# A change to a kernel

A Trainium2 kernel in raw Bass. Each change is traced through the code before it is run; then its result is given, and at the end why.

## The inputs

From the reference program:

~~~python
D_MODEL = 1024
BATCH = 1
SEQ = 256
DEPTH = 2
DEC_BATCH = 8
DEC_SEQ = 1
PAST_LEN = 256
PAGE_SIZE = 128
N_A_LAYERS = DEPTH // 2
N_B_LAYERS = DEPTH - N_A_LAYERS
N_DENSE = (DEPTH + 1) // 2
N_MOE = DEPTH // 2
GLA_HEADS = 4
GLA_KEY_DIM = D_MODEL // 2
GLA_VAL_DIM = D_MODEL
GLA_DK = GLA_KEY_DIM // GLA_HEADS
GLA_DV = GLA_VAL_DIM // GLA_HEADS
GLA_GATE_RANK = 16
GLA_GATE_NORM = 16.0
GLA_CHUNK = 64
GLA_IN_DIM = 2 * GLA_KEY_DIM + 2 * GLA_VAL_DIM + GLA_GATE_RANK
SB_HEADS = 16
SB_HEAD_DIM = D_MODEL // SB_HEADS
SB_QBLOCK = 128
SB_BIAS_INIT = -7.0
D_FF = 2816
N_EXPERTS = 8
TOP_K = 2
D_FF_EXPERT = 3584
EPS = 1e-6
kernel_name = "yoco_gla_stickbreaking_adaln_decoder_step"
~~~

The reference program's inputs, by name, type and shape:

~~~text
x_prompt: float32 [1, 256, 1024]
x_sample: float32 [8, 1, 1024]
cache_k: float32 [20, 128, 16, 64]
cache_v: float32 [20, 128, 16, 64]
state_gla: float32 [1, 8, 4, 128, 256]
page_table: int32 [8, 2]
c_prompt: float32 [1, 1024]
c_sample: float32 [8, 1024]
ada_w: float32 [2, 1024, 6144]
ada_b: float32 [2, 6144]
norm_mix: float32 [2, 1024]
norm_ffn: float32 [2, 1024]
gla_w_in: float32 [1, 1024, 3088]
gla_w_gate2: float32 [1, 16, 512]
gla_b_gate: float32 [1, 512]
gla_norm: float32 [1, 256]
gla_w_out: float32 [1, 1024, 1024]
kv_norm: float32 [1024]
kv_ada_w: float32 [1024, 2048]
kv_ada_b: float32 [2048]
kv_w: float32 [1024, 2048]
sb_w_q: float32 [1, 1024, 1024]
sb_b: float32 [1, 16]
sb_w_out: float32 [1, 1024, 1024]
ffn_w_gate_up: float32 [1, 1024, 5632]
ffn_w_down: float32 [1, 2816, 1024]
moe_w_router: float32 [1, 1024, 8]
moe_b_router: float32 [1, 8]
moe_w_gate_up: float32 [1, 8, 1024, 7168]
moe_w_down: float32 [1, 8, 3584, 1024]
final_norm: float32 [1024]
final_ada_w: float32 [1024, 2048]
final_ada_b: float32 [2048]
~~~

## The kernel

This version passes the check below. Parts that the changes do not touch are left out, as marked.

~~~python
from contextlib import ExitStack
import concourse.bass as bass
from concourse import mybir
ALU = mybir.AluOpType
ACT = mybir.ActivationFunctionType
AX = mybir.AxisListType
F32 = mybir.dt.float32
F32R = mybir.dt.float32r
U32 = mybir.dt.uint32
I32 = mybir.dt.int32
P = 128
D = 1024
KC = D // P
TP = 256
NB = 8
T = TP + NB
TT = 3
TOK = [P, P, NB]
NC9 = 1 + NB
STRIP = 32
STRIPS = P // STRIP
GH, DK, DV, C = 4, 128, 256, 64
# ... lines 23 to 25 left out
SH, SD = 16, 64
PAGES = 2
FF, FE, NE = 2816, 3584, 8
# ... lines 29 to 35 left out
RING = 3
# ... lines 37 to 39 left out
CAP = 96
ROUNDS = 3
OUT = D // (ROUNDS + 1)
# ... lines 43 to 86 left out
HALF_TILES = 4
UP_TILES = 4 * HALF_TILES
# ... lines 89 to 95 stand in the diff
SPLIT = [t for t in STREAM if t[0] not in ("k_cache", "v_cache", "ada")]
UNIT_AT = {t: 4 * n for n, t in enumerate(SPLIT)}
LATE = [UNIT_AT[kind, 0] + m for kind in ("gla_in", "gla_out", "sb_out") for m in range(AHEAD)]
NU = 4 * len(SPLIT)
# ... lines 100 to 116 left out
def build(nc, A, O, cap=CAP):
    y_prompt, y_sample, k_prompt, v_prompt, gla_prompt, k_sample, v_sample, gla_sample = O
    ctx = ExitStack()
    with ctx:
        def sb(name, shape, dt=F32):
            return ctx.enter_context(nc.sbuf_tensor(name, shape, dt))
# ... lines 123 to 127 left out
        stage = ExitStack()
# ... lines 129 to 131 left out
        stage = ExitStack()
# ... lines 133 to 141 left out
        ea = sb("ea", [P, GH, NB])
        top_i = sb("top_i", [P, TT, 8], U32)
        most = sb("most", [P, 1], I32)
        w_router = sb("w_router", [P, KC, NE])
        sb_bias = sb("sb_bias", [P, SH])
        router_bias = sb("router_bias", [P, NE])
        ident = sb("ident", [P, P])
        ones = sb("ones", [P, P])
        neg_after = sb("neg_after", [P, P])
        before = sb("before", [P, P])
# ... lines 152 to 157 stand in the diff
        tmp8 = sb("tmp8", [P, KC, NB])
        c_pad = sb("c_pad", [P, KC, STRIP])
        ada_row = sb("ada_row", [P, 2, 512])
        psum = ctx.enter_context(nc.psum_tensor("psum", [P, 8 * 512], F32))
        pb = [psum[:, i * 512:(i + 1) * 512] for i in range(8)]
        stages = ctx.enter_context(ExitStack())
        def st_sb(stage, name, shape, dt=F32):
            return stage.enter_context(nc.sbuf_tensor(name, shape, dt))
        hh = st_sb(stages, "hh", [P, KC, T], F32R)
        hl = st_sb(stages, "hl", [P, KC, T], F32R)
        stage = ExitStack()
# ... lines 169 to 171 left out
        def piece(at, shape, work=work):
# ... lines 173 to 181 left out
        crow, at = piece(0, [NC9, D])
        csilu, at = piece(at, [NC9, D])
        at = 0
        la, at = piece(at, [P, GH, T])
# ... lines 186 to 190 left out
        cum, at = piece(at, [P, 32, HALF])
        qd, at = piece(at, [P, 32, HALF])
        kd, at = piece(at, [P, 32, HALF])
        qo, at = piece(at, [P, 16, HALF])
        ko, at = piece(at, [P, 16, HALF])
        qe, at = piece(at, [P, GH, TP])
        dec, at = piece(at, [P, 16])
# ... lines 198 to 200 left out
        rT, at = piece(at, [GR, T])
        ktok, at = piece(at, [P, 2, GH * DK])
        st, at = piece(at, [P, 8, C])
# ... lines 204 to 207 left out
        k_rows, at = piece(at, [P, NB, DK])
        restart, _ = piece(at, [P, TP])
        rows_kv, at = piece(at, [P, 3 * P])
        ss_o, at = piece(at, [P, 2 * GH + 1])
# ... lines 212 to 219 left out
        stage = ExitStack()
# ... lines 221 to 225 left out
        stage = ExitStack()
        kvq = st_sb(stage, "kvq", [P, 24, T])
        work3 = st_sb(stage, "work3", [P, WORK3])
        kvtok, at = piece(0, [P, TT, 2 * D], work3)
        q_row, at = piece(at, [P, D], work3)
        q_rows = [h[:].rearrange("p k t -> p (k t)")[:, i * D:(i + 1) * D] for i in range(2)] + [q_row]
        p_buf, at = piece(at, [P, 2, 2, 384], work3)
        l_buf, at = piece(at, [P, 2, 2, 384], work3)
        zs, at = piece(at, [P, PAGES, NB, STRIP], work3)
        ls, at = piece(at, [P, PAGES, NB, SH], work3)
        own_v, at = piece(at, [P, 8, SD], work3)
        qs_tok, at = piece(at, [NB, D], work3)
        own, at = piece(at, [P, 8], work3)
        sel_own, at = piece(at, [P, STRIPS], work3)
# ... lines 240 to 242 left out
        ident_r = st_sb(stage, "ident_r", [P, P], F32R)
        sixty_fourth = st_sb(stage, "sixty_fourth", [P, P], F32R)
# ... lines 245 to 251 stand in the diff
        stage = ExitStack()
        gate_tok = st_sb(stage, "gate_tok", [P, TT, NE])
# ... lines 254 to 271 left out
        place = st_sb(over_h_tok, "place", [CAP, T])
        over_h_tok.close()
        h_tok = st_sb(stage, "h_tok", [P, TT, D])
        place_tok = ada_row[:, 0, 0:TT * CAP].rearrange("p (t c) -> p t c", t=TT)
# ... lines 276 to 278 left out
        row_gap = st_sb(stage, "row_gap", [P, TT])
# ... lines 280 to 292 stand in the diff
        routing.close()
        at = st_sb(gathered, "at", [P, FEC, CAP])
        silu_e = st_sb(gathered, "silu_e", [P, ROUNDS * 512])
        act_e = st_sb(gathered, "act_e", [P, ROUNDS * 512])
        y_e = st_sb(gathered, "y_e", [P, D])
        y_g = st_sb(gathered, "y_g", [P, D])
# ... lines 299 to 304 stand in the diff
        back.append(back[0])
# ... lines 306 to 312 left out
        def sel(b):
            return ident[0:NB, b:b + 1].to_broadcast([NB, P])
        S = {}
# ... lines 316 to 318 left out
        named("consts", "c_zero", "small_loaded", "c_loaded", "x_loaded", "vec_turned", "vec_kept",
# ... lines 320 to 333 left out
              "exps_s", "opv_done", "own_ready", "os_done_all", "os_hi", "os_lo", "logits_done",
# ... lines 335 to 341 stand in the diff
              "y_turned", "y_kept", "y_stored")
# ... lines 343 to 362 left out
        lands, count = [], [0] * RING
# ... lines 364 to 418 left out
        def rows(w, lo, n, c0=0, c1=D):
            return w[lo:lo + n * P, c0:c1].rearrange("(k p) c -> p k c", p=P)
        @block.sync
        def _(eng):
# ... lines 423 to 441 left out
            for n, (kind, i) in enumerate(STREAM):
                if (kind, i) == EARLY_TILE:
                    eng.wait_ge(S["z_done"], SH // 2)
                    to, src = load(2, 0)
                    eng.dma_start(to, src).then_inc(e_loaded[2], 16)
# ... lines 447 to 485 left out
            eng.wait_ge(S["kv_stored"], 16 * 6)
# ... lines 487 to 493 stand in the diff
                eng.dma_start(to, src).then_inc(e_loaded[j], 16)
            with eng.Fori(0, NE - 1) as it:
                for j in range(E_RING, PER_E + E_RING):
                    to, src = load(j, it)
                    value = eng.snap(it * PER_E + (j - E_RING + 1))
                    eng.wait_ge(S["tile_used"], value)
                    eng.dma_start(to, src).then_inc(e_loaded[j % E_RING], 16)
            for j in range(E_RING, PER_E):
                to, src = load(j, NE - 1)
                eng.wait_ge(S["tile_used"], (NE - 1) * PER_E + (j - E_RING + 1))
                eng.dma_start(to, src).then_inc(e_loaded[j % E_RING], 16)
        @block.gpsimd
        def _(eng):
            eng.memset(ones[:], 1.0).then_inc(S["consts"], 1)
            eng.memset(ident[:], 0.0).then_inc(S["consts"], 1)
            eng.memset(neg_ones[:], -1.0).then_inc(S["consts"], 1)
            eng.wait_ge(S["consts"], 3)
            eng.affine_select(out=ident[:], in_=ident[:], compare_op=ALU.not_equal, fill=1.0, base=0,
# ... lines 512 to 516 left out
            for lo in (0, C):
                eng.wait_ge(S["consts"], 6 + lo // C)
                eng.affine_select(out=upto[lo:lo + C, :], in_=ones[lo:lo + C, 0:C], compare_op=ALU.is_ge, fill=0.0, base=0,
                                  pattern=[[1, C]], channel_multiplier=-1).then_inc(S["consts"], 1)
            eng.wait_ge(S["consts"], 8)
            eng.memset(tiny[:], EPS)
            eng.iota(token_no[:], pattern=[[P, TT]], base=0, channel_multiplier=1, allow_small_or_imprecise_dtypes=True)
            eng.memset(restart, 1.0).then_inc(S["consts"], 1)
            eng.iota(iota[:], pattern=[[1, P]], base=0, channel_multiplier=0,
                     allow_small_or_imprecise_dtypes=True).then_inc(S["consts"], 1)
            eng.wait_ge(S["consts"], 10)
            eng.memset(restart.rearrange("p (c t) -> p c t", t=C)[:, :, 0:1], 0.0).then_inc(S["consts"], 1)
            eng.wait_ge(S["consts"], 11)
            for g in range(STRIPS):
                lo = g * STRIP
                eng.tensor_copy(of_sample[lo:lo + STRIP, :], ident[lo:lo + STRIP, lo + STRIP - NB:lo + STRIP]).then_inc(S["consts"], 1)
# ... lines 533 to 552 left out
            for b in range(NB):
                if b == S0:
                    eng.wait_ge(S["unit_used"], UNIT_AT["gla_out", 0])
# ... lines 556 to 565 left out
            eng.tensor_copy(ident_r[:], ident[:]).then_inc(S["att_consts"], 1)
# ... lines 567 to 569 left out
            for g in range(STRIPS):
                lo, at0 = g * STRIP, g % 2 * 2 + g // 2
                eng.wait_ge(S["att_consts"], 4 + 2 * g)
                eng.tensor_copy(own[lo:lo + STRIP, :],
                                ident[lo:lo + STRIP, lo + g % 2 * 8:lo + g % 2 * 8 + 8]).then_inc(S["att_consts"], 1)
                eng.wait_ge(S["att_consts"], 5 + 2 * g)
                eng.memset(sel_own[lo:lo + STRIP, at0:at0 + 1], 1.0).then_inc(S["att_consts"], 1)
# ... lines 577 to 588 left out
            for t, outs in ((0, (k_prompt, v_prompt)), (1, (k_prompt, v_prompt)), (2, (k_sample, v_sample))):
                for s, o in enumerate(outs):
                    flat = o.rearrange("b s h d -> (b s) (h d)")
                    lo = t * P if t < 2 else 0
                    eng.dma_start(flat[lo:lo + TOK[t], :],
                                  kvtok[0:TOK[t], t, s * D:(s + 1) * D]).then_inc(S["kv_stored"], 16)
# ... lines 595 to 606 stand in the diff
            with eng.If(busiest <= cap):
# ... lines 608 to 620 stand in the diff
                    eng.nop().then_inc(S["y_kept_free"], 1)
                for t in range(TT):
                    if t == 2:
                        eng.wait_ge(S["x_final"], 1)
                    for c in range(2):
                        eng.indirect_dma_start(back[t][0:TOK[t], c, :], None, expert_out,
                                               row_index(row_back, t, c)).then_inc(S[f"y_back{t}"], 16)
            with eng.Else():
                for t in range(TT):
                    eng.wait_ge(S["y_kept"], 2 * t + 2)
                    dst_y = (y_prompt[0, t * P:(t + 1) * P, :] if t < 2 else y_sample.rearrange("b s d -> (b s) d"))
                    eng.dma_start(dst_y, ytok[0:TOK[t], t, :]).then_inc(S["y_stored"], 16)
# ... lines 633 to 638 left out
        def _(eng):
# ... lines 640 to 702 left out
            eng.transpose(pb[4][:, P:P + VEC_B], h[0:VEC_B, 1, 0:P], ident[0:VEC_B, 0:VEC_B]).then_inc(S["vec_turned"], 1)
# ... lines 704 to 738 left out
            def project(kind, n_tiles, m, first=0, then=None):
                for i in range(first, n_tiles):
                    for js in ((0, 1, 2), (3,)) if i == 0 and m in (IN_FFN, IN_Q) else ((0,), (1,), (2,), (3,)):
# ... lines 742 to 744 left out
                        for k in range(KC):
# ... lines 746 to 749 left out
                            for j in js:
# ... lines 751 to 754 left out
                                if k == KC - 1:
                                    last.then_inc(S["unit_used"], 1)
# ... lines 757 to 781 left out
            def scores_o():
                eng.wait_ge(S["decayed"], 4)
                for c in range(NCH):
                    lo = c % 2 * C
                    for g in range(GH):
                        u, v = g * NCH + c, c // 2 * GH + g
                        to = pb[7][lo:lo + C, v * C:(v + 1) * C]
# ... lines 789 to 793 left out
            def turn_kv_s():
                eng.wait_ge(S["scores_kept"], 1)
                for g in range(GH):
                    to = pb[7][g * STRIP:(g + 1) * STRIP, :]
# ... lines 798 to 898 left out
            for i in range(2 * DOWN_ROWS):
                half, r = i // DOWN_ROWS, i % DOWN_ROWS
                ks = chunks_of("ffn_down", i)
                for j in range(4):
# ... lines 903 to 913 left out
                    last.then_inc(S["unit_used"], 1)
# ... lines 915 to 937 left out
            def z_products(g):
                if g >= 2:
                    eng.wait_ge(S["p_exp"], g - 1)
                to = [pb[2 * (g % 2) + a] for a in range(2)]
# ... lines 942 to 964 left out
            def values(g):
# ... lines 966 to 968 left out
                to = [pb[4][a * SD:(a + 1) * SD, 0:TP] for a in range(2)]
# ... lines 970 to 1035 left out
            def turn_h(i):
                t, a = i // 2, i % 2
                if i >= 2:
                    eng.wait_ge(S["h_tok_kept"], i - 1)
# ... lines 1040 to 1056 left out
            for t in range(TT):
                n = TOK[t]
                to = pb[5][0:n, t * NE:(t + 1) * NE]
                eng.matmul(to, before[0:n, 0:n], chosen[0:n, t, :], start=True, stop=t == 0)
                for s in range(t):
                    eng.matmul(to, ones[:, 0:n], chosen[:, s, :], start=False, stop=s == t - 1)
            for t in range(TT):
                n = TOK[t]
# ... lines 1065 to 1070 stand in the diff
                                      start=t == 0, stop=t == TT - 1)
                return last
# ... lines 1073 to 1078 stand in the diff
                for e in range(lo, hi):
                    last = find(e, pb[3])
            last.then_inc(S["rows_found"], 1)
# ... lines 1082 to 1084 left out
            with eng.If(busiest <= cap):
                eng.wait_ge(S["last_gains"], 1)
                for n, row in enumerate((mod[:, GATE[FFN1]:GATE[FFN1] + KC, 0], gain[:, FINAL, :, 0],
# ... lines 1088 to 1099 stand in the diff
                        for s in range(4):
                            last = eng.matmul(outs[r][s * STRIP:(s + 1) * STRIP, :].rearrange("p (c i) -> p c i", c=4),
                                              tokens[:, r * STRIP:(r + 1) * STRIP], pieces[:, :, s, :], start=first, stop=stop,
                                              skip_group_check=True)
                    return last
                def rounds(outs, tokens, j, k, width, first, stop, opens):
                    for r in range(ROUNDS):
                        start = first and r in opens
                        w, rest = expert_cols(j, k, r * width, width), expert_cols(j, k, ROUNDS * width, width)
                        for g in range(ROUNDS):
                            strip = slice(g * STRIP, (g + 1) * STRIP)
                            eng.matmul(outs[r][strip, :], tokens[:, strip], w, start=start, stop=stop, skip_group_check=True)
                        last = eng.matmul(outs[r][CAP:P, :], tokens[:, r * STRIP:(r + 1) * STRIP], rest, start=start, stop=stop,
                                          skip_group_check=True)
                    return last
                down_outs = [psum[:, 6 * 512 + r * OUT:6 * 512 + (r + 1) * OUT] for r in range(ROUNDS)]
                def turn_x():
                    for i in range(4):
# ... lines 1118 to 1124 stand in the diff
                def turn_place():
                    eng.wait_ge(S["rows_placed"], 6)
                    eng.wait_ge(S["once_kept"], 1)
                    for t in range(TT):
                        n = TOK[t]
                        last = eng.transpose(pb[3][0:CAP, t * P:t * P + n], place_tok[0:n, t, :], ident[0:n, 0:n])
# ... lines 1131 to 1136 left out
                def last_samples():
                    eng.wait_ge(S["y_e_kept"], NE + 1)
                    for k in range(KC):
                        last = eng.matmul(pb[5][:, k * NB:(k + 1) * NB], y_e[0:CAP, k * P:(k + 1) * P], place[:, TP:T],
                                          start=True, stop=True)
                    last.then_inc(S["back_turned"], 1)
                def last_tokens(t):
                    tokens = slice(t * P, (t + 1) * P)
                    eng.wait_ge(S["y_g_kept"], 1)
                    eng.matmul(pb[2 * t], place[:, tokens], y_g[0:CAP, 0:512], start=True, stop=True)
                    eng.wait_ge(S["y_g_kept"], 3)
# ... lines 1148 to 1160 stand in the diff
                            if tile == 0 and s == 0 and e + half >= 1:
                                eng.wait_ge(S["e_silu"], 2 * e + half)
                            if tile == 0 and s == 1 and e + half >= 1:
                                eng.wait_ge(S["gate_up_kept"], 2 * e + half)
                            if tile == 0 and s == 1 and e + half == 0:
                                eng.wait_ge(S["rows_placed"], 7)
                            expert_landed(eng, e, j)
                            width = HALVES[half][1]
                            outs = [pb[3 * s + r][:, 0:width] for r in range(ROUNDS)]
                            for n in range(2):
                                k = 2 * tile + n
                                last = up_rounds(outs, xe[:, k, :], j, n, width, k == 0, k == KC - 1)
                        else:
# ... lines 1174 to 1178 left out
                            expert_landed(eng, e, j)
                            for k in range(DOWN_CHUNKS[i]):
# ... lines 1181 to 1189 stand in the diff
                last_tokens(1)
                last_samples()
                eng.wait_ge(S["ss_s"], 1)
                eng.matmul(pb[7][:, 0:NB], ones[:], squares_s[:], start=True, stop=True).then_inc(S["sum_s"], 1)
                eng.wait_ge(S["hs_final"], 1)
                for k in range(KC):
# ... lines 1196 to 1202 stand in the diff
                    last = eng.transpose(pb[4][0:NE, t * P:t * P + n], gate_tok[0:n, t, :], ident[0:n, 0:n])
                last.then_inc(S["gateT_done"], 1)
# ... lines 1205 to 1251 left out
        def _(eng):
            steps = [0]
            def link(ins):
                steps[0] += 1
                ins.then_inc(S["act_step"], 1)
                eng.wait_ge(S["act_step"], steps[0])
            def split(m, late=False):
# ... lines 1259 to 1264 left out
                if m >= UNITS:
                    eng.wait_ge(S["unit_used"], m - UNITS + 1)
                if kind == "gla_out" and i == 0 and m % UNITS in S_UNITS:
                    eng.wait_ge(S[f"s0_moved{S0 + 2 * S_UNITS.index(m % UNITS)}"], 32)
                eng.copy(unit(w_hi, kind, m, ks), quarter(slot(kind, i), kind, m % 4, ks)).then_inc(S["hi_ready"], 1)
# ... lines 1270 to 1276 left out
            eng.copy(c_pad[:, :, 0:NC9], pb[5][:, 0:P].rearrange("p (k c) -> p k c", c=16)[:, :, 0:NC9]).then_inc(S["c_kept"], 1)
            def ada_copy(i):
# ... lines 1279 to 1284 left out
                eng.copy(ada_row[:, part % 2, :], part_bank(i)).then_inc(S["ada_copied"], 1)
# ... lines 1286 to 1314 left out
            eng.copy(hh[:, :, TP:T], h[:, :, TP:T]).then_inc(S["hsh_ready"], 1)
# ... lines 1316 to 1321 left out
            def norm(m, splits=True, during=(), after=None):
# ... lines 1323 to 1333 left out
                else:
                    eng.wait_ge(S["unit_used"], UNIT_AT["sb_q", 1] + 4)
                if m in SHORT:
                    eng.wait_ge(S["hs_ready"], m + 1)
                    eng.copy(hh[:, :, TP:T], h[:, :, TP:T]).then_inc(S["hsh_ready"], 1)
# ... lines 1339 to 1347 left out
                for k in range(KC + 1):
# ... lines 1349 to 1352 left out
                    if splits and k >= 1:
# ... lines 1354 to 1356 left out
                        eng.copy(hh[:, k - 1, :], h[:, k - 1, :]).then_inc(S["hh_ready"], 1)
            def block(kind, i):
                u = UNIT_AT[kind, i // 4] + i % 4
                split(u + AHEAD)
                eng.wait_ge(S["unit_used"], u + 1)
# ... lines 1362 to 1367 left out
            eng.copy(rT, pb[5][0:GR, 0:T]).then_inc(S["r_kept"], 1)
# ... lines 1369 to 1382 left out
            def keep_v(t):
# ... lines 1384 to 1386 left out
                eng.copy(ktok[:, t, :], pb[6]).then_inc(S["v_kept"], 1)
            for i in range(24):
# ... lines 1389 to 1394 left out
                got = block("gla_in", i)
# ... lines 1396 to 1402 left out
                if i == 22:
                    eng.wait_ge(S["kvs_turned"], 1)
                    eng.copy(rows_kv, pb[7][:, 0:3 * P]).then_inc(S["kvs_kept"], 1)
            def scale_o(t):
                eng.wait_ge(S["o_done"], t + 1)
                got = [pb[4 + 2 * t + g // 2][:, (g % 2) * DV:(g % 2 + 1) * DV] for g in range(GH)]
# ... lines 1409 to 1425 left out
            for b in range(NB):
                if b in BESIDE_STATES:
                    ada(4 * BESIDE_STATES[b], 4 * BESIDE_STATES[b] + 4)
                if b in (4, 6):
                    t = b // 6
                    eng.wait_ge(S["o_gated"], 2 * t + 2)
                    eng.copy(by_half(hh, t), by_half(h, t)).then_inc(S["o_hi"], 1)
# ... lines 1433 to 1441 left out
            eng.copy(hh[:, :, TP:T], h[:, :, TP:T]).then_inc(S["hh_ready"], KC)
# ... lines 1443 to 1448 left out
            for i in range(FFC + 1):
                if i < FFC:
                    if i % 2 == 0 and i // 2 in BESIDE_UP:
                        ada_copy(BESIDE_UP[i // 2])
                    got = block("ffn_up", 2 * i)
                    if i >= 2:
                        eng.wait_ge(S["kept_dve"], empt[BLOCK_AT["ffn_up", 2 * i - 4]][1])
                    eng.activation(silu_a[:, i % 2, :], got, ACT.Silu).then_inc(S["silu_done"], 1)
                    split(UNIT_AT["ffn_up", i // 2] + i % 2 * 2 + 1 + AHEAD)
                if i >= 1:
                    eng.wait_ge(S["kept_dve"], empt[BLOCK_AT["ffn_up", 2 * i - 2]][1])
                    eng.copy(act_hi[:, i - 1, :], act32[:, (i - 1) % 2, :]).then_inc(S["act_hi_ready"], 1)
# ... lines 1461 to 1463 left out
            for i in range(8):
                eng.activation(kvq[:, 16 + i, :], block("sb_q", i), ACT.Copy, scale=float(SD) ** -0.5).then_inc(S["kept_act"], 1)
# ... lines 1466 to 1468 left out
            eng.copy(qs_tok[:, 512:D], pb[5][0:NB, :]).then_inc(S["qs_kept"], 1)
            def keep_kv(i):
                t, q = TURNS[i]
                eng.wait_ge(S["kv_turned"], i + 1)
                eng.copy(kvtok[0:TOK[t], t, q * 512:(q + 1) * 512], pb[6 + i % 2][0:TOK[t], :]).then_inc(S["kv_kept"], 1)
            for i in range(16):
                eng.copy(kvq[:, i, :], block("kv", i)).then_inc(S["kept_act"], 1)
# ... lines 1476 to 1493 left out
            for g in range(G + 1):
# ... lines 1495 to 1499 left out
                if g >= 1:
                    eng.wait_ge(S["pv_done"], g)
                    eng.copy(hh[:, g - 1, 0:TP], pb[4][:, 0:TP]).then_inc(S["hh_ready"], 1)
# ... lines 1503 to 1514 left out
            eng.copy(hh[:, :, TP:T], rows_s).then_inc(S["os_hi"], 1)
# ... lines 1516 to 1520 left out
            eng.copy(lg8[:], pb[4][0:NE, 0:T]).then_inc(S["lg_kept"], 1)
# ... lines 1522 to 1531 stand in the diff
                    send_rows(i // 2 - 1)
# ... lines 1533 to 1537 left out
            ada_copy(31)
            eng.preload_act_table_set("silu_and_others")
# ... lines 1540 to 1548 stand in the diff
                eng.dma_start(last_rows.rearrange("n (k p) -> k n p", p=P),
                              last_kept.rearrange("k (n p) -> k n p", n=3)).then_inc(S["last_sent"], 16)
# ... lines 1551 to 1557 stand in the diff
                        eng.wait_ge(S["tile_used"], it * PER_E + (half * 2 + 1) * HALF_TILES)
                        if half == 1:
                            eng.wait_ge(S["gate_up_kept"], it * 2 + 1)
                        eng.activation(silu_e[:, 0:ROUNDS * width].rearrange("p (r c) -> p r c", r=ROUNDS),
                                       psum[:, 0:ROUNDS * 512].rearrange("p (r c) -> p r c", r=ROUNDS)[:, :, 0:width],
                                       ACT.Silu).then_inc(S["e_silu"], 1)
                def keep_last_columns(it):
                    eng.wait_ge(S["tile_used"], it * PER_E + PER_E)
                    eng.wait_ge(S["y_kept_free"], it + 1)
                    for r in range(ROUNDS):
                        last = eng.copy(y_e[r * STRIP:(r + 1) * STRIP, ROUNDS * OUT:D],
                                        psum[CAP:P, 6 * 512 + r * OUT:6 * 512 + (r + 1) * OUT])
                    return last
                def keep_first_columns():
# ... lines 1572 to 1578 stand in the diff
                eng.preload_act_table_set("sqrt_and_others")
                keep_last_columns(NE - 1).then_inc(S["y_e_kept"], 1)
# ... lines 1581 to 1599 left out
            with eng.Else():
                eng.wait_ge(S["gateT_done"], 1)
                eng.copy(gateT[:], pb[4][0:NE, 0:T]).then_inc(S["gateT_kept"], 1)
                for e in range(NE):
                    eng.wait_ge(S["gbc_done"], e + 1)
                    eng.copy(gate_bc[:, e, :], pb[6 + e % 2][:, 0:T]).then_inc(S["gbc_kept"], 1)
# ... lines 1606 to 1613 left out
                for i in range(6):
                    t, a = i // 2, i % 2
                    eng.wait_ge(S["y_turned"], i + 1)
                    eng.copy(ytok[0:TOK[t], t, a * 512:(a + 1) * 512], pb[4 + i % 2][0:TOK[t], :]).then_inc(S["y_kept"], 1)
        @block.vector
        def _(eng):
            steps = [0]
            def link(ins):
                steps[0] += 1
                ins.then_inc(S["dve_step"], 1)
                eng.wait_ge(S["dve_step"], steps[0])
# ... lines 1625 to 1633 left out
                                  unit(w_hi, kind, m, ks), ALU.subtract).then_inc(S["lo_ready"], 1)
            def first_splits(kind, first=0):
# ... lines 1636 to 1641 stand in the diff
            def ada_add(i):
# ... lines 1643 to 1646 left out
                if len(blocks) > 1:
                    n = 2 if split_source(i) else 4
                    for b in range(0, 4, n):
                        cols = slice(4 * blocks[b], 4 * (blocks[b] + n))
                        got = part_bank(i).rearrange("p (k g c) -> p g k c", k=4, c=STRIP)[:, b:b + n, :, 0:NC9]
# ... lines 1652 to 1657 left out
                to, got = mod[:, 4 * o:4 * o + 4, :], part_bank(i).rearrange("p (k g c) -> p k c g", k=4, c=STRIP)
# ... lines 1659 to 1756 left out
            def add_to_x(got, k, gate, parted, value):
                xs, ts = x[:, k, TP:T], tmp8[:, k, :]
                eng.scalar_tensor_tensor(x[:, k, 0:TP], got[:, 0:TP], mod[:, gate + k, 0:1], x[:, k, 0:TP], ALU.mult, ALU.add)
                eng.tensor_tensor(ts, got[:, TP:T], mod[:, gate + k, 1:NC9], ALU.mult).then_inc(parted, 1)
                eng.wait_ge(parted, value)
                return eng.tensor_tensor(xs, xs, ts, ALU.add)
            def add_block(kind, i, gate):
# ... lines 1764 to 1767 left out
                eng.wait_ge(S["unit_used"], u + 1)
# ... lines 1769 to 1814 left out
            eng.tensor_copy(q_pad[:, :, 0:NB * STRIP:STRIP + 1], big[:, 0:GH, TP:T]).then_inc(S["q_pad_ready"], 1)
            eng.wait_ge(S["scores_done"], 1)
            got = pb[7].rearrange("p (u t) -> p u t", t=C)
# ... lines 1818 to 1823 left out
            eng.tensor_tensor(k_rows, rows_kv[:, 0:P].unsqueeze(1).to_broadcast([P, NB, DK]),
                              of_sample[:].unsqueeze(2).to_broadcast([P, NB, DK]), ALU.mult).then_inc(S["k_rows_ready"], 1)
# ... lines 1826 to 1858 left out
            def roots(n, lo, hi):
                eng.wait_ge(S["o_root"], n + 1)
                eng.reciprocal(ss_o[:, lo:hi], ss_o[:, lo:hi]).then_inc(S["o_rstd"], 1)
# ... lines 1862 to 1900 left out
            for i in range(FFC + 1):
                if i < FFC:
# ... lines 1903 to 1910 left out
                    eng.wait_ge(S["unit_used"], u + 2)
# ... lines 1912 to 1939 left out
            eng.wait_ge(S["unit_used"], UNIT_AT["sb_q", 1] + 4)
# ... lines 1941 to 1978 left out
            def own_values(i):
# ... lines 1980 to 1982 left out
                eng.tensor_tensor(own_v, pb[5].rearrange("p (h d) -> p h d", h=8),
                                  own.unsqueeze(2).to_broadcast([P, 8, SD]), ALU.mult).then_inc(S["own_ready"], 1)
# ... lines 1985 to 2047 left out
            def pick_rows(lo, hi):
                n = (hi - lo) * TT
                return eng.tensor_tensor(picks[:, lo * TT:hi * TT, :], slot_no[:].unsqueeze(1).to_broadcast([P, n, CAP]),
                                         slot_m[:, lo:hi, :].rearrange("p e t -> p (e t)").unsqueeze(2).to_broadcast([P, n, CAP]),
                                         ALU.is_equal)
            pick_rows(0, 1).then_inc(S["rows_placed"], 1)
# ... lines 2054 to 2062 stand in the diff
            link(eng.reciprocal(w1[:, 0:TT], w1[:, 0:TT]))
            link(eng.tensor_tensor(w2[:, 0:TT], e2[:, 0:TT], w1[:, 0:TT], ALU.mult))
# ... lines 2065 to 2067 left out
            with eng.If(busiest <= cap):
# ... lines 2069 to 2083 left out
                link(eng.tensor_tensor(row_move[:], with_last[:], row_gap[:].unsqueeze(1).to_broadcast([P, 2, TT]), ALU.mult))
# ... lines 2085 to 2089 left out
                eng.tensor_copy(row_back[:], slot_sum[:])
# ... lines 2091 to 2101 stand in the diff
                        eng.tensor_tensor(y_g[0:CAP, cols], y_p[0:CAP, cols], row_bc[0:CAP, 0, cols],
                                          ALU.mult).then_inc(S["y_g_kept"], 1)
                    eng.wait_ge(S["y_e_kept"], NE)
# ... lines 2105 to 2111 stand in the diff
                eng.wait_ge(S["last_spread"], 48)
                def early(t):
                    n = TOK[t]
                    eng.wait_ge(S[f"y_back{t}"], 32)
                    if t == 2:
                        to = back[2][0:n, 1, :]
                        link(eng.tensor_scalar(to, to, w_early[0:n, 1, t:t + 1], None, ALU.mult))
                        eng.scalar_tensor_tensor(to, back[2][0:n, 0, :], w_early[0:n, 0, t:t + 1], to,
# ... lines 2120 to 2126 left out
                def one_expert(it, between=((), ())):
                    for half in range(2):
                        width = HALVES[half][1]
                        by_round = lambda v: v[:, 0:ROUNDS * width].rearrange("p (r c) -> p r c", r=ROUNDS)
                        eng.wait_ge(S["tile_used"], it * PER_E + (half + 1) * 2 * HALF_TILES)
                        eng.wait_ge(S["e_silu"], it * 2 + (half + 1))
                        if half == 1:
                            eng.wait_ge(S["at_kept"], it * 2 + 1)
                        eng.tensor_tensor(by_round(act_e), by_round(silu_e),
                                          psum[:, 3 * 512:6 * 512].rearrange("p (r c) -> p r c", r=ROUNDS)[:, :, 0:width],
                                          ALU.mult).then_inc(S["gate_up_kept"], 1)
                        eng.wait_ge(S["gate_up_kept"], it * 2 + (half + 1))
                        lo, n = HALVES[half][0] // P, width // STRIP
                        for r in range(ROUNDS):
                            turned = eng.transpose(at[:, lo:lo + n, r * STRIP:(r + 1) * STRIP].rearrange("p (c k) t -> p c k t", c=4),
                                                   act_e[:, r * width:(r + 1) * width].rearrange("p (c i k) -> p c k i", c=4, i=STRIP))
                        turned.then_inc(S["at_kept"], 1)
                        for also in between[half]:
# ... lines 2145 to 2151 stand in the diff
                    link(eng.tensor_tensor(tmp8[:], got, mod[:, GATE[FFN1]:GATE[FFN1] + KC, 1:NC9], ALU.mult))
                    link(eng.tensor_tensor(xs, xs, tmp8[:], ALU.add))
# ... lines 2154 to 2156 left out
                eng.wait_ge(S["tile_used"], NE * PER_E)
# ... lines 2158 to 2184 left out
            with eng.Else():
# ... lines 2186 to 2190 left out
                with eng.Fori(0, NE) as it:
                    for n in range(FEC):
                        if n in (0, 16):
                            eng.wait_ge(S["pair_silu"], it * FEC + (16 if n == 0 else FEC))
                            eng.nop().then_inc(S["tile_used"], HALF_TILES)
# ... lines 2196 to 2202 left out
                        if n in (15, FEC - 1):
                            eng.nop().then_inc(S["tile_used"], HALF_TILES)
                    for n in range(64):
# ... lines 2206 to 2208 left out
                        if n % 8 == 7:
                            eng.nop().then_inc(S["tile_used"], 1)
# ... lines 2211 to 2230 left out
~~~

## The check

Each version is built for the chip and then run in the instruction-level simulator with its race detector on. The run must end, and the outputs must be finite and agree with the reference within bounds. A version can fail by a data race, a semaphore race, a deadlock, NaN or inf, wrong values, a read of memory that it has not written, or a refusal by the build. The simulator fills memory that was never written with NaN and refuses most reads of bytes that still belong to an earlier tile.

## Change 1, to the kernel above

~~~diff
--- before.py
+++ after.py
@@ -89,7 +89,6 @@
 DOWN_CHUNKS = (4, 4, 4, 4, 3, 3, 3, 3)
 PER_E = UP_TILES + len(DOWN_CHUNKS)
 EARLY_TILE = ("ada", 30)
-ROWS_TURN_AT = 21
 EARLY_AT = 19
 WORK = 13 * 1024 + 96
 WORK3 = WORK - 3 * P - SH
@@ -152,6 +151,7 @@
         neg_ones = sb("neg_ones", [P, P])
         upto = sb("upto", [P, C])
         tiny = sb("tiny", [P, 1])
+        quarter_no = sb("quarter_no", [P, 1])
         token_no = sb("token_no", [P, TT])
         of_sample = sb("of_sample", [P, NB])
         iota = sb("iota", [P, P])
@@ -245,7 +245,7 @@
         bias_r = st_sb(stage, "bias_r", [P, SH], F32R)
         stage.close()
         q_scratch = nc.dram_tensor("q_scratch", [NB, D], F32)[:]
-        h_rows = nc.dram_tensor("h_rows", [T, D], F32)[:]
+        h_rows = nc.dram_tensor("h_rows", [4 * T, OUT], F32)[:]
         expert_out = nc.dram_tensor("expert_out", [(NE - 1) * CAP, D], F32)[:]
         last_rows = nc.dram_tensor("last_rows", [3, D], F32)[:]
         stages.close()
@@ -280,13 +280,14 @@
         row_move = st_sb(stage, "row_move", [P, 2, TT])
         slot_m = st_sb(stage, "slot_m", [P, NE, TT])
         slot_no = st_sb(stage, "slot_no", [P, CAP])
+        spread = st_sb(stage, "spread", [CAP, ROUNDS, P])
         token_r = st_sb(stage, "token_r", [P, TT, 2], F32R)
-        row_from = st_sb(stage, "row_from", [P, NE], U32)
+        row_found = st_sb(stage, "row_found", [P, NE])
         x_tok = st_sb(stage, "x_tok", [P, 2, D])
         e_ring += [st_sb(stage, "e_ring2", [P, TILE])] + [ring[slot] for slot in OLD_SLOTS]
         gathered = ExitStack()
         row_bc = st_sb(gathered, "row_bc", [P, 3, D])
-        xe_rows = st_sb(gathered, "xe_rows", [CAP, D])
+        xe_rows = st_sb(gathered, "xe_rows", [P, ROUNDS, OUT])
         xe = st_sb(gathered, "xe", [P, KC, CAP])
         routing = ExitStack()
         picks = st_sb(routing, "picks", [P, NE * TT, CAP], F32R)
@@ -299,6 +300,8 @@
         gate_s = st_sb(gathered, "gate_s", [NB, 2, NB])
         square_sum = st_sb(gathered, "square_sum", [P, 2])
         squares_s = st_sb(gathered, "squares_s", [P, NB])
+        row_from = st_sb(gathered, "row_from", [P, NE, ROUNDS], U32)
+        row_quarter = st_sb(gathered, "row_quarter", [P, NE, ROUNDS])
         gathered.close()
         last_kept = y_g[0:KC, 0:3 * P]
         back.append(h[:].rearrange("p k t -> p (k t)")[:, 0:2 * D].rearrange("p (c d) -> p c d", c=2))
@@ -335,7 +338,7 @@
               "gates_exp", "gates_exp_done", "gates_ready", "count_done", "most_ready", "h_tok_turned", "h_tok_kept",
               "lg_kept", "lg_turned", "rows_found", "rows_placed", "h_rows_sent", "expert_rows",
               "last_sent", "last_spread", "y_e_sent", "y_back0", "y_back1", "y_back2",
-              "tile_used", "xe_turned", "xe_act_kept", "xe_dve_kept", "gate_up_kept", "e_silu",
+              "tile_used", "row_index_ready", "spread_ready", "xe_kept", "gate_up_kept", "e_silu",
               "y_e_kept",
               "down_part", "gateT_done", "gateT_kept", "gbc_done", "gbc_kept", "gate_half_done",
               "pair_done", "pair_silu", "pair_kept", "gated_ready", "down_done", "down_kept", "experts_done",
@@ -487,7 +490,7 @@
             eng.wait_ge(S["unit_used"], NU)
             for j in (0, 1, *range(3, E_RING)):
                 if j == 3:
-                    eng.wait_ge(S["expert_rows"], 16)
+                    eng.wait_ge(S["expert_rows"], 16 * ROUNDS)
                 if j >= E_RING - RING:
                     eng.wait_ge(*read_out(*STREAM[LAST_IN[j - (E_RING - RING)]]))
                 to, src = load(j, 0)
@@ -595,12 +598,17 @@
             def row_index(rows, t, c):
                 return bass.IndirectOffsetOnAxis(rows[0:TOK[t], c * TT + t:c * TT + t + 1], 0)
             def expert_rows(e):
-                eng.indirect_dma_start(xe_rows[:], None, h_rows,
-                                       bass.IndirectOffsetOnAxis(row_from[0:CAP, e:e + 1], 0)).then_inc(S["expert_rows"], 16)
+                for r in range(ROUNDS):
+                    eng.indirect_dma_start(xe_rows[:, r, :], None, h_rows,
+                                           bass.IndirectOffsetOnAxis(row_from[:, e, r:r + 1], 0)).then_inc(S["expert_rows"], 16)
             def send_outputs(to, of):
                 eng.dma_start(to, of[0:CAP, :]).then_inc(S["y_e_sent"], 16)
+            eng.wait_ge(S["unit_used"], NU)
+            eng.tensor_copy(spread[:].rearrange("p r (q i) -> p r q i", q=4),
+                            ident[0:CAP, 0:CAP].rearrange("p (r i) -> p r i", r=ROUNDS).unsqueeze(2)
+                            .to_broadcast([CAP, ROUNDS, 4, STRIP])).then_inc(S["spread_ready"], 1)
             eng.wait_ge(S["h_rows_sent"], 16 * TT)
-            eng.wait_ge(S["rows_placed"], 2)
+            eng.wait_ge(S["row_index_ready"], 1)
             expert_rows(0)
             eng.wait_ge(S["most_ready"], 1)
             busiest = eng.value_load(most[0:1, 0:1], min_val=0, max_val=T)
@@ -608,13 +616,14 @@
                 eng.wait_ge(S["last_sent"], 16)
                 for n in range(3):
                     eng.dma_start(row_bc[:, n, :], last_rows[n].partition_broadcast(P)).then_inc(S["last_spread"], 16)
-                eng.wait_ge(S["rows_placed"], 5)
-                eng.wait_ge(S["xe_turned"], 2)
+                eng.wait_ge(S["row_index_ready"], 2)
+                eng.wait_ge(S["xe_kept"], 1)
                 expert_rows(1)
                 eng.nop().then_inc(S["y_kept_free"], 1)
                 for e in range(NE - 1):
-                    eng.wait_ge(S["xe_turned"], 2 * (e + 2))
-                    expert_rows(min(e + 2, NE - 1))
+                    if e + 2 < NE:
+                        eng.wait_ge(S["xe_kept"], e + 2)
+                        expert_rows(e + 2)
                     eng.wait_ge(S["y_e_kept"], e + 1)
                     send_outputs(expert_out[e * CAP:(e + 1) * CAP, :], y_e)
                     eng.wait_ge(S["y_e_sent"], 16 * (e + 1))
@@ -1065,6 +1074,13 @@
                 last = eng.matmul(pb[5][:, TT * NE:(TT + 1) * NE], ones[0:n, :], chosen[0:n, t, :], start=t == 0, stop=t == 2)
             last.then_inc(S["count_done"], 1)
             ada_whole(30)
+            def spread_rows(lo, hi, to):
+                eng.wait_ge(S["spread_ready"], 1)
+                for r in range(ROUNDS):
+                    last = eng.matmul(to[:, r * (hi - lo):(r + 1) * (hi - lo)],
+                                      spread[:, r, :],
+                                      row_found[0:CAP, lo:hi], start=True, stop=True)
+                last.then_inc(S["rows_found"], 1)
             def find(e, bank):
                 for t in range(TT):
                     last = eng.matmul(bank[0:CAP, 2 * e:2 * e + 2], picks[0:TOK[t], e * TT + t, :], token_r[0:TOK[t], t, :],
@@ -1073,6 +1089,8 @@
             eng.wait_ge(S["rows_placed"], 1)
             find(0, pb[4]).then_inc(S["rows_found"], 1)
             ada_whole(31)
+            eng.wait_ge(S["rows_placed"], 2)
+            spread_rows(0, 1, pb[4][:, 16:16 + ROUNDS])
             ada_turn(30)
             for lo, hi, value in ((1, 4, 3), (4, NE, 4)):
                 eng.wait_ge(S["rows_placed"], value)
@@ -1088,12 +1106,6 @@
                                          mod[:, SHIFT[FINAL]:SHIFT[FINAL] + KC, 0])):
                     last = eng.transpose(pb[2][0:KC, n * P:(n + 1) * P], row, ident[:])
                 last.then_inc(S["once_turned"], 1)
-                def turn_rows(bank0):
-                    for a in range(2):
-                        for k in range(4):
-                            last = eng.transpose(pb[bank0 + a][:, k * CAP:(k + 1) * CAP], xe_rows[:, (4 * a + k) * P:(4 * a + k + 1) * P],
-                                                 ident[0:CAP, 0:CAP])
-                        last.then_inc(S["xe_turned"], 1)
                 def up_rounds(outs, tokens, j, k, width, first, stop):
                     pieces = expert_cols(j, k, 0, 4 * width).rearrange("p (c s i) -> p c s i", c=4, s=4)
                     for r in range(ROUNDS):
@@ -1118,7 +1130,7 @@
                         t, a = i // 2, i % 2
                         bank = (0, 1, 4, 5)[i]
                         if bank == 4:
-                            eng.wait_ge(S["rows_placed"], 2)
+                            eng.wait_ge(S["row_index_ready"], 1)
                         for j in range(4):
                             last = eng.transpose(pb[bank][:, j * P:(j + 1) * P], x[:, 4 * a + j, t * P:(t + 1) * P], ident[:])
                         last.then_inc(S["once_turned"], 1)
@@ -1148,13 +1160,12 @@
                     last = eng.matmul(pb[2 * t + 1], place[:, tokens], y_g[0:CAP, 512:D], start=True, stop=True)
                     last.then_inc(S["back_turned"], 1)
                 turn_x()
-                eng.wait_ge(S["expert_rows"], 16)
-                turn_rows(6)
+                eng.wait_ge(S["rows_placed"], 6)
+                spread_rows(1, NE, pb[6][:, 0:ROUNDS * (NE - 1)])
                 turn_place()
                 eng.wait_ge(S["once_kept"], 5)
                 for e in range(NE):
-                    eng.wait_ge(S["xe_act_kept"], e + 1)
-                    eng.wait_ge(S["xe_dve_kept"], e + 1)
+                    eng.wait_ge(S["xe_kept"], e + 1)
                     for j in range(PER_E):
                         if j < UP_TILES:
                             half, s, tile = j // (2 * HALF_TILES), j % (2 * HALF_TILES) // HALF_TILES, j % HALF_TILES
@@ -1181,9 +1192,6 @@
                                 c = sum(DOWN_CHUNKS[:i]) + k
                                 last = rounds(down_outs, at[:, c, :], j, k, OUT, c == 0, c == FEC - 1, opens=(0, 2))
                         last.then_inc(S["tile_used"], 1)
-                        if j == ROWS_TURN_AT and e + 1 < NE:
-                            eng.wait_ge(S["expert_rows"], 16 * (e + 2))
-                            turn_rows(3)
                         if j == EARLY_AT and e + 1 == NE:
                             turn_early_s()
                 last_tokens(0)
@@ -1196,7 +1204,7 @@
                     last = eng.transpose(pb[5 + k // 4][0:NB, k % 4 * P:(k % 4 + 1) * P], h[:, k, TP:T], ident[:])
                 last.then_inc(S["hs_turned"], 1)
             with eng.Else():
-                eng.wait_ge(S["expert_rows"], 16)
+                eng.wait_ge(S["expert_rows"], 16 * ROUNDS)
                 eng.wait_ge(S["down_kept"], 1)
                 for t in range(TT):
                     n = TOK[t]
@@ -1522,10 +1530,11 @@
             def keep_h_tok(i):
                 t, a = i // 2, i % 2
                 eng.wait_ge(S["h_tok_turned"], i + 1)
-                eng.copy(h_tok[0:TOK[t], t, a * 512:(a + 1) * 512], pb[6 + i % 2][0:TOK[t], :]).then_inc(S["h_tok_kept"], 1)
+                eng.copy(h_tok[0:TOK[t], t, :].rearrange("p (q k i) -> p k q i", q=4, i=STRIP)[:, 4 * a:4 * a + 4, :, :],
+                         pb[6 + i % 2][0:TOK[t], :].rearrange("p (k q i) -> p k q i", k=4, q=4)).then_inc(S["h_tok_kept"], 1)
             def send_rows(t):
                 eng.wait_ge(S["h_tok_kept"], 2 * t + 2)
-                eng.dma_start(h_rows[t * P:t * P + TOK[t], :], h_tok[0:TOK[t], t, :]).then_inc(S["h_rows_sent"], 16)
+                eng.dma_start(h_rows[4 * t * P:4 * (t * P + TOK[t]), :].rearrange("(t q) c -> t (q c)", q=4), h_tok[0:TOK[t], t, :]).then_inc(S["h_rows_sent"], 16)
             for i in range(2 * TT):
                 keep_h_tok(i)
                 if i in (2, 4):
@@ -1540,9 +1549,6 @@
             eng.wait_ge(S["most_ready"], 1)
             busiest = eng.value_load(most[0:1, 0:1], min_val=0, max_val=T)
             with eng.If(busiest <= cap):
-                def keep_rows(count, bank=3):
-                    eng.wait_ge(S["xe_turned"], count)
-                    eng.copy(xe[:, 0:4, :], pb[bank][:, 0:4 * CAP].rearrange("p (k c) -> p k c", k=4)).then_inc(S["xe_act_kept"], 1)
                 eng.wait_ge(S["once_turned"], 1)
                 eng.copy(last_kept, pb[2][0:KC, 0:3 * P]).then_inc(S["once_kept"], 1)
                 eng.wait_ge(S["once_kept"], 1)
@@ -1551,7 +1557,6 @@
                 for i in range(4):
                     eng.wait_ge(S["once_turned"], i + 2)
                     eng.copy(x_tok[:, i // 2, i % 2 * 512:(i % 2 + 1) * 512], pb[(0, 1, 4, 5)[i]]).then_inc(S["once_kept"], 1)
-                keep_rows(1, 6)
                 def one_expert(it):
                     for half in range(2):
                         width = HALVES[half][1]
@@ -1572,7 +1577,6 @@
                     eng.copy(y_e[0:CAP, 0:ROUNDS * OUT], psum[0:CAP, 6 * 512:6 * 512 + ROUNDS * OUT]).then_inc(S["y_e_kept"], 1)
                 with eng.Fori(0, NE - 1) as it:
                     one_expert(it)
-                    keep_rows(it * 2 + 3)
                     keep_last_columns(it)
                     keep_first_columns()
                 one_expert(NE - 1)
@@ -1636,6 +1640,8 @@
                 for m in range(first, AHEAD):
                     split(UNIT_AT[kind, 0] + m, late=True)
             eng.memset(c_pad[:], 0.0).then_inc(S["c_zero"], 1)
+            for q in range(4):
+                eng.memset(quarter_no[q * STRIP:(q + 1) * STRIP, :], float(q))
             for k in range(KC):
                 eng.wait_ge(S["x_turned"], k + 1)
                 eng.tensor_copy(x[:, k, :], pb[6 + k % 2][:, 0:T]).then_inc(S["x_kept"], 1)
@@ -2054,9 +2060,15 @@
             link(eng.tensor_reduce(w1[:, 7:8], pb[5][:, TT * NE:(TT + 1) * NE], AX.X, ALU.max))
             eng.tensor_copy(most[:], w1[:, 7:8]).then_inc(S["most_ready"], 1)
             eng.wait_ge(S["rows_found"], 1)
-            eng.tensor_copy(row_from[0:CAP, 0:1], pb[4][0:CAP, 0:1]).then_inc(S["rows_placed"], 1)
+            eng.tensor_copy(row_found[0:CAP, 0:1], pb[4][0:CAP, 0:1]).then_inc(S["rows_placed"], 1)
             pick_rows(1, 4).then_inc(S["rows_placed"], 1)
             pick_rows(4, NE).then_inc(S["rows_placed"], 1)
+            def index_rows(lo, hi, got):
+                to = row_quarter[:, lo:hi, :]
+                link(eng.tensor_scalar(to, got.rearrange("p (r e) -> p e r", r=ROUNDS), 4.0, quarter_no[:, 0:1], ALU.mult, ALU.add))
+                eng.tensor_copy(row_from[:, lo:hi, :], to).then_inc(S["row_index_ready"], 1)
+            eng.wait_ge(S["rows_found"], 2)
+            index_rows(0, 1, pb[4][:, 16:16 + ROUNDS])
             eng.wait_ge(S["most_ready"], 1)
             eng.wait_ge(S["gates_exp_done"], 1)
             link(eng.tensor_scalar(w1[:, 0:TT], e2[:, 0:TT], 1.0, None, ALU.add))
@@ -2091,11 +2103,14 @@
                 for t in range(TT):
                     eng.tensor_scalar(place_tok[:, t, :], slot_no[:], slot_m[:, NE - 1, t:t + 1], w_last[:, t:t + 1],
                                       ALU.is_equal, ALU.mult)
-                eng.wait_ge(S["rows_found"], 2)
-                eng.tensor_copy(row_from[0:CAP, 1:NE], pb[3][0:CAP, 2:2 * NE].rearrange("p (e n) -> p e n", n=2)[:, :, 0]).then_inc(S["rows_placed"], 2)
-                def keep_rows(count, bank=4):
-                    eng.wait_ge(S["xe_turned"], count)
-                    eng.tensor_copy(xe[:, 4:KC, :], pb[bank][:, 0:4 * CAP].rearrange("p (k c) -> p k c", k=4)).then_inc(S["xe_dve_kept"], 1)
+                eng.wait_ge(S["rows_found"], 3)
+                eng.tensor_copy(row_found[0:CAP, 1:NE], pb[3][0:CAP, 2:2 * NE].rearrange("p (e n) -> p e n", n=2)[:, :, 0]).then_inc(S["rows_placed"], 2)
+                def turn_rows(landings):
+                    eng.wait_ge(S["expert_rows"], landings)
+                    for r in range(ROUNDS):
+                        turned = eng.transpose(xe[:, :, r * STRIP:(r + 1) * STRIP],
+                                               xe_rows[:, r, :].rearrange("p (k i) -> p k i", i=STRIP))
+                    turned.then_inc(S["xe_kept"], 1)
                 def gate_rows():
                     y_p = psum[:, 6 * 512:6 * 512 + ROUNDS * OUT]
                     for cols in (slice(0, 512), slice(512, ROUNDS * OUT)):
@@ -2105,7 +2120,9 @@
                     cols = slice(ROUNDS * OUT, D)
                     eng.tensor_tensor(y_g[0:CAP, cols], y_e[0:CAP, cols], row_bc[0:CAP, 0, cols],
                                       ALU.mult).then_inc(S["y_g_kept"], 1)
-                keep_rows(2, 7)
+                eng.wait_ge(S["rows_found"], 4)
+                index_rows(1, NE, pb[6][:, 0:ROUNDS * (NE - 1)])
+                turn_rows(16 * ROUNDS)
                 eng.wait_ge(S["once_turned"], 6)
                 eng.wait_ge(S["h_rows_sent"], 16 * TT)
                 eng.tensor_copy(place[:], pb[3][0:CAP, 0:T]).then_inc(S["rows_placed"], 1)
@@ -2145,7 +2162,7 @@
                             also()
                 with eng.Fori(0, NE - 1) as it:
                     one_expert(it)
-                    keep_rows(it * 2 + 4)
+                    turn_rows(it * (16 * ROUNDS) + 32 * ROUNDS)
                 xs, hs = x[:, :, TP:T], h[:, :, TP:T]
                 def add_samples(bank):
                     got = pb[bank][:, 0:KC * NB].rearrange("p (k b) -> p k b", b=NB)
~~~

### Trace

1. Hunks in order.
 - `ROWS_TURN_AT` goes.
 - `quarter_no` [P,1] is added.
 - `h_rows` becomes [4T, OUT] = [1056, 256].
 - `spread` [96,3,128] and `row_found` [P,8] are added. `xe_rows` becomes [P,3,256]. `row_from`, now [P,8,3], moves to the end of `gathered`, and `row_quarter` [P,8,3] is added there.
 - Semaphores: three names leave; `row_index_ready`, `spread_ready` and `xe_kept` come in.
 - Sync waits for 48 on `expert_rows`.
 - GpSimd builds `spread` and issues three gathers per expert.
 - PE gains `spread_rows` into pb[4] and pb[6], and loses `turn_rows` (banks 6, 7, 3, 4).
 - ACT permutes `h_tok` and loses `keep_rows`.
 - DVE writes `quarter_no`, forms indices and does the transposes.

2. Feature order. ACT stores bank column (k, q, i) at `h_tok` position (q, k, i), with k from 4a to 4a+3. Position q*256 + k*32 + i therefore holds feature k*128 + q*32 + i. `send_rows` views rows 4t..4t+3 as one 1024-wide row, so `h_rows[4t+q]` is quarter q. For t=2 the rows are 1024..1055, which fit in 1056.

3. Indices. `spread[c, r, q*32+i]` is `ident[c, r*32+i]`. The product `spread[:, r, :]`.T @ `row_found[0:96, lo:hi]` gives partition q*32+i the row of slot r*32+i. `tensor_scalar` forms 4*row + `quarter_no`, and the four memsets at partitions 0, 32, 64, 96 give q. The largest value is 4*263+3 = 1055, in bounds. A slot without a token has 0 and reads row q. The PSUM column order is r*(hi-lo)+e, and `"p (r e) -> p e r"` matches it for widths 1 and 7 (21 columns). These are fp32 operands with small integers, so the values are exact.

4. Transpose. `xe_rows[q*32+b, r, k*32+a]` is feature k*128+q*32+a of slot r*32+b. The Vector transpose works in 32×32 blocks, as the Trainium skill's VectorE page says, so block k of strip q lands as `xe[q*32+a, k, r*32+b]`. That is feature k*128+p of the slot, which is what `up_rounds` reads. Three rounds cover 96 columns, and nothing in `xe` stays unwritten.

5. `rows_placed` and `rows_found`. `rows_placed`: pick 0 →1, `row_found` column 0 →2, picks →3 and →4, the +2 →6, `place` →7. `rows_found`: `find(0)` 1, first spread 2, last of the two find groups 3, second spread 4. DVE waits for 1, 2, 3, 4 in that order, and PE waits for `rows_placed` 1, 2, 3, 4, 6, 7. Is there a cycle? DVE stops at `rows_found` 2, needing PE past `ada_whole(31)`, `rows_placed` 2 and `spread_ready`. By then DVE has already posted 4, and GpSimd posts `spread_ready` after `unit_used` NU only. The body of `ada_whole` is left out; no printed line makes it need DVE work placed after `index_rows`.

6. Bank 4. `find(0, pb[4])` writes columns 0:2. DVE reads column 0 and posts `rows_placed` 2. PE then writes columns 16:19. DVE reads them under `link` and posts `row_index_ready` 1. `turn_x` waits for that before bank 4, so reads and writes alternate. Each spread product is a single start/stop matmul, so `has_written` clearing harms no open group there.

7. Bank 6. The old first user waited for `expert_rows`, which implied all six `h_tok_kept`. Now PE waits only for `rows_placed` 6. Can ACT still be reading pb[6] for i=4? PE also waited for `last_gains` on entering the `If`. The final gains need tile 31, whose `ada_copy(31)` follows the whole `keep_h_tok` loop on ACT's in-order queue. The line posting `last_gains` is left out, but its name and place agree. After the spread, DVE reads pb[6] before the first `turn_rows`. PE's later bank 6 writes (down products) come after `xe_kept` 1, so that closes.

8. Bank 3. DVE reads the find results and posts 6; `turn_place` waits for 6; the `place` copy posts 7; PE waits for 7 before s == 1. The removed mid-expert turns in banks 3 and 4 leave only the `gate_up_kept` and `e_silu` waits, which cover banks 0 to 5.

9. Gather loop. `expert_rows(0)`: 48. First `turn_rows(48)` → `xe_kept` 1 → `expert_rows(1)`: 96. At it=0 DVE waits for 96 and posts 2. GpSimd e=0 waits for 2 and issues expert 2. Middle, it=3: 3*48+96 = 240 = five experts, posts 5, and e=3 issues expert 5. Last, it=6: 384 = 8*48, `xe_kept` 8; e=5 issued expert 7 after 7, and e=6 issues none. PE waits for e+1, up to 8.

10. Shared semaphore. The DMA page of the Trainium skill warns that two in-flight transfers on one semaphore can fill each other's count. Here three share it, but each wait asks for all three in full, and the next three start only after `xe_kept`, so an intermediate count is never trusted.

11. Overwrites. `xe` is rewritten after DVE waited for `it*PER_E + 16`, the end of all up tiles. `xe_rows` is refilled after `xe_kept`, attached to the last of three in-order transposes. ACT's `silu_e` reuse is ordered because PE's tiles for the next expert follow `xe_kept`, hence DVE's reads. The y chain: GpSimd waits for `xe_kept` e+2 before sending y of e. That needs DVE's pass e, which needs PE tiles of e, and y of e-1 was already released. No cycle.

12. Same-engine reads. `quarter_no` is memset at DVE's start and read after many linked, completed steps. `row_quarter` is linked before the copy. In `row_from`, columns 1..7 are written apart from expert 0's bytes that the gather reads.

13. Space and overlay. Growth is 1536 + 192 + 4 - 1024 = about 0.7 KiB; the total cannot be formed. `row_from` comes after `routing.close()`; does it lie over `picks`? `at` alone is 28*96*4 = 10752 bytes against 9216 for `picks`, so no. `row_from` may lie over the tail of `work3`, whose attention readers finished before PE's last units; DVE got there through `rows_found` 2. In the `Else` its bytes are freed after `expert_rows` 48 on PE.

14. `spread` lies in early stage bytes, over the former `hh`/`hl`/`kvq` area. GpSimd waits for `unit_used` NU, after PE's last read of split operands. Could the last norm still use scratch there? Its scratch lines are left out; nothing printed shows such a use. The copy itself is SBUF to SBUF on 96 partitions, with shapes [96,3,4,32] on both sides, legal for GpSimd.

15. Weighing. Layout, indices, counts and bank hand-overs all close. The riskiest new access is GpSimd's early write of `spread` over old stage bytes, closed by `eng.wait_ge(S["unit_used"], NU)` as far as printed lines show. Next is PE's write to pb[6] without the old wait, closed by `last_gains`. The forecast is a pass, with leftover risk of a race or of space.

Verdict before the run: it passes the check (chance of passing: 77 in 100).

### Result

The version passed the check.

## Why change 1 passed

A near version failed with a data race:

~~~text
RaceCondition: Serialization hazard (Pool instruction with Q7 core 2 writing SBUF partitions 32-47 then Pool instruction with Q7 core 0 writing SBUF partitions 32-47): the earlier instruction is Pool instruction #14 and engine Pool is only synchronized with Pool instructions through #13 when the current instruction issues; two Q7 cores both reading, or both writing, the same 16 SBUF partitions at the same time can corrupt data and hang the Pool engine (seen on trn2 hardware). Make the Pool engine wait for the earlier instruction's completion before it issues the current one.
Earlier instruction:
[cut]
~~~

From that version to this one:

~~~diff
--- before.py
+++ after.py
@@ -524,6 +524,4 @@
             eng.wait_ge(S["consts"], 8)
             eng.memset(tiny[:], EPS)
-            for q in range(4):
-                eng.memset(quarter_no[q * STRIP:(q + 1) * STRIP, :], float(q))
             eng.iota(token_no[:], pattern=[[P, TT]], base=0, channel_multiplier=1, allow_small_or_imprecise_dtypes=True)
             eng.memset(restart, 1.0).then_inc(S["consts"], 1)
@@ -1643,4 +1641,6 @@
                     split(UNIT_AT[kind, 0] + m, late=True)
             eng.memset(c_pad[:], 0.0).then_inc(S["c_zero"], 1)
+            for q in range(4):
+                eng.memset(quarter_no[q * STRIP:(q + 1) * STRIP, :], float(q))
             for k in range(KC):
                 eng.wait_ge(S["x_turned"], k + 1)
~~~

The easiest place to break was the strip constant behind the gather indices. `index_rows` needs `quarter_no` to hold q on each 32-partition strip, so it takes four memsets at partitions 0, 32, 64 and 96.

The version that passed issues them on the Vector block, `eng.memset(quarter_no[q * STRIP:(q + 1) * STRIP, :], float(q))`, right after the `c_pad` memset. The near version had them on Pool, directly after `eng.memset(tiny[:], EPS)`, which carries no increment.

The message gives the rule that two Q7 cores may not both read or both write the same 16 partitions at the same time, so Pool must wait for the earlier instruction. It does not state how cores are counted, but core 0 writing partitions 32-47 shows that they count from the operand's start partition. A memset starting at partition 32 gives core 0 partitions 32-47. A full-span memset starting at 0 gives core 2 those partitions, which matches the reported pair. Instruction #14 is therefore likely the `tiny` memset: `eng.wait_ge(S["consts"], 8)` stands just before it, and nothing waits after it. The message as printed, cut after `Earlier instruction:`, does not name the pair.

Vector has no Q7 split, so the move removes the hazard. The many `link` waits on `dve_step` before `index_rows` come long after these writes. Pool's `upto` strips are protected by waits such as `eng.wait_ge(S["consts"], 6 + lo // C)`.

The trace in hindsight. The forecast was right. Steps 2, 3, 4 and 9 carried it: feature order, index arithmetic, 32×32 blocks and the landing counts up to 384 all recount. Step 12 closed the `quarter_no` order on Vector but never asked why those memsets must not sit on Pool without a wait before them, so the nearest failure was missed. Steps 5, 7 and 14 rested partly on left-out lines (the `ada_whole` body, the `last_gains` increment, scratch use of the last norm). For the simulator's run, the pass settles the doubts over races and space; the chip was not run.

To carry over. When a change adds memsets or copies that start at partition 32, 64 or 96, check which engine issues them. On Pool, look for a wait after the last instruction that covered those partitions from another start.
